# Hybrid layer step: S5 and LRU scans, gated mix, feed-forward network

A Trainium2 kernel in Tile, and a series of changes to it. Each change is traced through the code, then its result is given.

Weights are cut into `units`; in the part traced below, `fetch_to` loads each on SP into one of four "raw" slots, and `split_next` rounds it on ACT into a "wh" tile (`u["hi"]`) and subtracts on DVE into a "wl" tile (`u["lo"]`), three slots each. `mtile` multiplies three hi/lo products on PE into a "q" tile of [128, 1024] fp32, and the four "q" slots take up all eight PSUM banks of 2 KiB. The modulation weights of groups 1 and 2 are units made with `split=False`, which `mod_step` reads straight from "raw", accumulating eight steps in `mq[g]`. The kernel runs under `tc.manual_schedule()`; the Trainium skill's PSUM page states that the ScalarE, VectorE and GpSimd queues are strict FIFO and that matmuls start and complete in program order. A tile whose slot is still held therefore stops its engine's queue until earlier readers finish, and Tile supplies the semaphores.

## The inputs

The reference program's inputs, by name, type and shape:

~~~text
x_prompt: float32 [1, 128, 1024]
x_sample: float32 [1, 512, 1024]
c: float32 [1, 1024]
state_lru: float32 [1, 1, 2, 1024]
state_s5_re: float32 [1, 1, 2, 32, 64]
state_s5_im: float32 [1, 1, 2, 32, 64]
c_ctx: float32 [1024]
w_mod: float32 [1, 1024, 6144]
b_mod: float32 [1, 6144]
g_pre_mix: float32 [1, 1024]
g_post_mix: float32 [1, 1024]
g_pre_ffn: float32 [1, 1024]
g_post_ffn: float32 [1, 1024]
w_in: float32 [1, 1024, 2560]
conv_w: float32 [1, 4, 1024]
conv_b: float32 [1, 1024]
lru_w_r: float32 [1, 2, 16, 64, 64]
lru_b_r: float32 [1, 2, 1024]
lru_w_i: float32 [1, 2, 16, 64, 64]
lru_b_i: float32 [1, 2, 1024]
lru_lambda: float32 [1, 2, 1024]
s5_a_re: float32 [1, 2, 32, 64]
s5_a_im: float32 [1, 2, 32, 64]
s5_log_dt: float32 [1, 2, 32]
s5_b_re: float32 [1, 2, 32, 64, 16]
s5_b_im: float32 [1, 2, 32, 64, 16]
s5_c_re: float32 [1, 2, 32, 16, 64]
s5_c_im: float32 [1, 2, 32, 16, 64]
s5_d: float32 [1, 512]
s5_w_glu: float32 [1, 512, 512]
s5_b_glu: float32 [1, 512]
w_proj_lru: float32 [1, 1024, 1024]
w_proj_s5: float32 [1, 512, 1024]
w_gate: float32 [1, 1024, 2048]
b_gate: float32 [1, 2048]
w_out: float32 [1, 1024, 1024]
w_ff_in: float32 [1, 1024, 5632]
w_ff_out: float32 [1, 2816, 1024]
~~~

## The kernel

This version passes the check below. Parts that the changes do not touch are left out, as marked.

~~~python
import math
from collections import deque
from contextlib import ExitStack
import concourse.bass as bass
import concourse.tile as tile
from concourse import mybir
from concourse.masks import make_identity
from concourse._compat import with_exitstack
F32 = mybir.dt.float32
F32R = mybir.dt.float32r
AF = mybir.ActivationFunctionType
ALU = mybir.AluOpType
PSUM = bass.MemoryType.PSUM
DRAM = bass.MemoryType.DRAM
D = 1024
KD = D // 128
NP = 128
NS = 512
T = NP + NS
HT = T // 2
TW = 648
TS = T + 2
GRID_W = 64
NCH = 81
# ... lines 25 to 28 left out
DFF = 2816
KFF = DFF // 128
EPS = 1e-6
DBG = {}
@with_exitstack
def hybrid_step_kernel(ctx: ExitStack, tc: tile.TileContext, A, y_prompt, y_sample, o_lru, o_re, o_im):
    nc = tc.nc
    PE, ACT, DVE, POOL, SP = nc.tensor, nc.scalar, nc.vector, nc.gpsimd, nc.sync
    ctx.enter_context(tc.manual_schedule())
    cp = ctx.enter_context(tc.tile_pool(name="const", bufs=1, side="left"))
    wp = ctx.enter_context(tc.tile_pool(name="weights", bufs=3, side="left"))
    hp = ctx.enter_context(tc.tile_pool(name="hn", bufs=2, side="left"))
    tp = ctx.enter_context(tc.tile_pool(name="tok", bufs=20, side="left"))
    psm = tc.tile_pool(name="ps", bufs=4, space=PSUM)
    ps = psm.__enter__()
    dp = ctx.enter_context(tc.tile_pool(name="dram", bufs=1, space=DRAM))
    def tt(out, a, b, op, eng=None):
        (eng or DVE).tensor_tensor(out=out, in0=a, in1=b, op=op)
    def act(out, in_, func, **kw):
        ACT.activation(out=out, in_=in_, func=func, **kw)
    def mm(out, lhsT, rhs, start, stop):
        PE.matmul(out, lhsT=lhsT, rhs=rhs, start=start, stop=stop, skip_group_check=True)
    def psq(name):
        return ps.tile([128, 1024], F32, tag="q", name=name)
    def ttile(name, shape=(128, TW), dt=F32, pool=None):
        return (pool or tp).tile(list(shape), dt, tag="t", name=name)
# ... lines 55 to 67 left out
    def bg_mark(name):
        bg.append((0.0, name))
    def dump(name, ap):
        if name in DBG:
            SP.dma_start(out=DBG[name], in_=ap)
    ident = cp.tile([128, 128], F32, name="ident")
    make_identity(nc, ident)
    halfpi = cp.tile([128, 1], F32, name="halfpi")
    POOL.memset(halfpi, math.pi / 2)
    def transpose(out, in_):
        k = in_.shape[0]
        PE.transpose(out, in_, ident[0:k, 0:k])
    def warm(func):
        act(cp.tile([128, 2], F32, tag="shift", bufs=2, name="warm")[:, 0:1], halfpi, func)
    def keep_busy(n, src=None):
        q = psq("busy")
        src = ident if src is None else src
        for _ in range(n):
            transpose(q[0:src.shape[-1], 0:128], src)
    units = []
    state = {"fetched": 0, "split": 0, "cap": 2}
    def unit(src, shape, split=True):
        units.append({"src": src, "shape": list(shape), "split": split})
        return len(units) - 1
    def fetch_to(n):
        while state["fetched"] < min(n, state["cap"]):
            u = units[state["fetched"]]
            pool, tag, bufs = u.get("rawpool", (wp, "raw", 4))
            u["raw"] = pool.tile(u["shape"], F32, tag=tag, bufs=bufs, name="raw")
            SP.dma_start(out=u["raw"], in_=u["src"])
            state["fetched"] += 1
    def split_next(eng=None, lo_eng=None, late=None):
        while state["split"] < len(units):
            i = state["split"]
            u = units[i]
            state["split"] += 1
            if not u["split"]:
                continue
            fetch_to(i + 1)
            pool, bufs = u.get("pool", (wp, 3))
            u["hi"] = pool.tile(u["shape"], F32R, tag="wh", bufs=bufs, name="wh")
            u["lo"] = pool.tile(u["shape"], F32R, tag="wl", bufs=bufs, name="wl")
            if eng is None:
                act(u["hi"], u["raw"], AF.Copy)
            else:
                eng.tensor_copy(out=u["hi"], in_=u["raw"])
            if late is None:
                tt(u["lo"], u["raw"], u["hi"], ALU.subtract, lo_eng)
            else:
                late.append(lambda: tt(u["lo"], u["raw"], u["hi"], ALU.subtract))
            fetch_to(i + 5)
            return True
        return False
    def use(i, ahead=2, eng=None):
        while True:
            done = [j for j in range(state["split"], len(units)) if units[j]["split"]]
            nxt = done[0] if done else len(units)
            n_ahead = sum(units[j]["split"] for j in range(i + 1, nxt))
            if nxt > i and (n_ahead >= ahead or not done):
                break
            split_next(eng)
        return units[i]["hi"], units[i]["lo"]
    def split_act(hi, lo, src, hi_eng="act", lo_eng=None):
        if hi_eng == "act":
            act(hi, src, AF.Copy)
        else:
            hi_eng.tensor_copy(out=hi, in_=src)
        tt(lo, src, hi, ALU.subtract, lo_eng)
    def mtile(q, w, x, ks, first=True, last=True, halves=(0, 1), ht=HT):
        n = len(ks)
        for a, k in enumerate(ks):
            wh, wl = w[a]
            xh, xl = x[k]
            for b, (ww, xx) in enumerate(((wh, xh), (wh, xl), (wl, xh))):
                for h in halves:
                    e = xx.shape[-1] if h else ht
                    mm(q[:, 512 - ht + h * ht:512 - ht + e], ww, xx[:, h * ht:e],
                       first and a == 0 and b == 0, last and a == n - 1 and b == 2)
    def wblocks(i, n=KD, c0=0, ahead=2, eng=None):
        hi, lo = use(i, ahead, eng)
        return [(hi[:, k, c0:c0 + 128], lo[:, k, c0:c0 + 128]) for k in range(n)]
    def colmajor(w, c0, n=128):
        return w[:, c0:c0 + n].rearrange("(k p) c -> p k c", p=128)
    w_in, w_gate, w_mod = A["w_in"][0], A["w_gate"][0], A["w_mod"][0]
    w_plru, w_ps5, w_out = A["w_proj_lru"][0], A["w_proj_s5"][0], A["w_out"][0]
    w_ffi, w_ffo, w_glu = A["w_ff_in"][0], A["w_ff_out"][0], A["s5_w_glu"][0]
    U_XS = [unit(colmajor(w_in, 2048 + m * 128), (128, KD, 128)) for m in range(4)]
    U_G, U_MOD = [], {1: [], 2: []}
    def mod_units(g, k):
        for a in range(2):
            c0 = g * 2048 + a * 1024
            U_MOD[g].append(unit(w_mod[k * 128:(k + 1) * 128, c0:c0 + 1024], (128, 1024), split=False))
    GO = [m for m in range(16) if m != 7] + [7]
    for m in range(15):
        U_G.append(unit(colmajor(w_gate, GO[m] * 128), (128, KD, 128)))
        if 6 <= m < 14:
            mod_units(1, m - 6)
    U_XA, U_GA = [], []
    U_GLU = None
    for c in range(0, 8, 2):
        for j in range(2):
            U_XA.append(unit(colmajor(w_in, (c + j) * 128), (128, KD, 128)))
        for j in range(2):
            U_GA.append(unit(colmajor(w_in, 1024 + (c + j) * 128), (128, KD, 128)))
            if c + j == 1:
                U_GLU = [unit(w_glu[:, m * 256:m * 256 + 256].rearrange("(k p) c -> p k c", p=128), (128, 4, 256))
                         for m in range(2)]
    U_G.append(unit(colmajor(w_gate, GO[15] * 128), (128, KD, 128)))
    U_PS = [unit(w_ps5[:, m * 256:m * 256 + 256].rearrange("(k p) c -> p k c", p=128), (128, 4, 256))
            for m in range(4)]
    NP1, KP = 3, 6
    U_PL, U_WO = {}, []
    items = [("a", m) for m in range(NP1)] + [("f", NP1), ("b", 0)] + [("f", m) for m in range(NP1 + 1, 8)]
    for j, (part, m) in enumerate(items + [("o", k) for k in range(8)]):
        if 2 <= j < 10:
            mod_units(2, j - 2)
        if part == "o":
            U_WO.append(unit(w_out[m * 128:(m + 1) * 128, :], (128, 1024)))
        elif part == "f":
            U_PL[part, m] = unit(colmajor(w_plru, m * 128), (128, KD, 128))
        elif part == "a":
            U_PL[part, m] = unit(w_plru[0:KP * 128, m * 128:(m + 1) * 128].rearrange("(k p) c -> p k c", p=128),
                                 (128, KP, 128))
        else:
            U_PL[part, m] = unit(w_plru[KP * 128:, 0:NP1 * 128].rearrange("(k p) c -> p k c", p=128),
                                 (128, KD - KP, NP1 * 128))
    U_FI = []
    for m in range(KFF):
        U_FI.append([unit(colmajor(w_ffi, c), (128, KD, 128), split=m < 3) for c in (m * 128, DFF + m * 128)])
    U_FO = [[unit(w_ffo[b * 256:(b + 1) * 256, h * 512:(h + 1) * 512].rearrange("(k p) c -> p k c", p=128),
                  (128, 2, 512)) for b in range(KFF // 2)] for h in range(2)]
    s5p = tc.tile_pool(name="s5", bufs=1, side="right")
    s5 = s5p.__enter__()
    stp = tc.tile_pool(name="start", bufs=1, side="right")
# ... lines 202 to 205 left out
    lr = st.tile([64, N5], F32, name="lr")
    li = st.tile([64, N5], F32, name="li")
    ldt = st.tile([64, 1], F32, name="ldt")
# ... lines 209 to 211 left out
    def htile(name, dt, n):
        return hp.tile([128, KD * TS], dt, tag="H", name=name)[:, 0:n]
# ... lines 214 to 218 left out
    def b_load():
        for i, nm in enumerate(("s5_b_re", "s5_b_im", "s5_b_re")):
            ACT.dma_start(out=br[:, i, :], in_=A[nm][0].rearrange("d g p h -> (d g) (p h)"))
    rows = ttile("rows")
    vrow, h0row, srow, brow = rows[:, 0:128], rows[0:64, 128:256], rows[0:16, 256:384], rows[0:56, 384:512]
    POOL.dma_start(out=brow[0:48], in_=A["b_mod"][0].rearrange("(k p) -> k p", p=128))
    POOL.dma_start(out=brow[48:56], in_=A["g_pre_mix"][0].rearrange("(k p) -> k p", p=128))
    VOFF = {}
    off = 0
    DVE.memset(vrow, 0.0)
    for name, n in (("g_pre_ffn", 8), ("conv_w", 32), ("conv_b", 8), ("s5_d", 4),
                    ("s5_b_glu", 4), ("b_gate", 16), ("lru_b_r", 16), ("lru_b_i", 16), ("lru_lambda", 16)):
        src = A[name][0]
        if len(src.shape) == 2:
            src = src.rearrange("a (k p) -> (a k) p", p=128)
        else:
            src = src.rearrange("(k p) -> k p", p=128)
        POOL.dma_start(out=vrow[off:off + n], in_=src)
        VOFF[name] = off
        off += n
    POOL.dma_start(out=srow, in_=A["state_lru"][0, 0].rearrange("d (k p) -> (d k) p", p=128))
    POOL.dma_start(out=h0row[0:32], in_=A["state_s5_re"][0, 0].rearrange("d (g a) p -> (d g) (a p)", a=2))
    POOL.dma_start(out=h0row[32:64], in_=A["state_s5_im"][0, 0].rearrange("d (g a) p -> (d g) (a p)", a=2))
    wm, wmg = {}, []
    def wm_load(a, k, tag):
        if tag == "gp1":
            if not wmg:
                wmg.append(s5.tile([128, 4, 1024], F32, tag="gp1", name="wmg"))
            t = wmg[0][:, k % 4]
        else:
            t = wp.tile([128, 1024], F32, tag=tag, bufs=4 if tag == "raw" else 3, name="wm")
        SP.dma_start(out=t, in_=w_mod[k * 128:(k + 1) * 128, a * 1024:(a + 1) * 1024])
        wm[a, k] = t
# ... lines 252 to 254 left out
    cst = cp.tile([128, KD, 32], F32, name="cst")
# ... lines 256 to 263 left out
    dt = st.tile([64, 1], F32, name="dt")
    act(dt, ldt, AF.Exp)
    rr = st.tile([64, 12, N5], F32, name="rr")
    (R_LRD, R_LID, R_N, R_RED, R_SIN, R_COS, R_MAG, R_ARE, R_AIM, R_DEN, R_T, R_U) = range(12)
    def R(i):
        return rr[:, i, :]
# ... lines 270 to 275 left out
    def b_layout(i):
        q = psq("q_b")
        for h in range(H5):
            transpose(q[:, h * 64:(h + 1) * 64], brv[:, h, i:i + 2, :])
        qv = q.rearrange("p (h d g) -> p d g h", d=2, g=32)
        late_b.append(lambda d: act(B2[i][d], qv[:, d], AF.Copy) if i else DVE.tensor_copy(out=B2[i][d], in_=qv[:, d]))
    DVE.tensor_scalar(out=R(R_LID), in0=li, scalar1=dt, scalar2=None, op0=ALU.mult)
    MAGIC = 12582912.0
# ... lines 284 to 290 left out
    PIF = 3.1415925
    DVE.tensor_scalar(out=R(R_RED), in0=R(R_RED), scalar1=PIF, scalar2=-PIF, op0=ALU.min, op1=ALU.max)
    ss = st.tile([128, 16], F32, name="ss")
# ... lines 294 to 308 left out
    dup = st.tile([64, 4, 2, N5], F32, name="dup")
    def rows_factor():
# ... lines 311 to 325 left out
        for i, src in enumerate((R_ARE, R_AIM, R_MAG, R_COS)):
            DVE.tensor_copy(out=dup[:, i], in_=R(src).unsqueeze(1).to_broadcast([64, 2, N5]))
    PR = s5.tile([128, 9, 96], F32, name="PR")
    PI = s5.tile([128, 9, 96], F32, name="PI")
    AX = s5.tile([128, 2, 2, 32], F32, name="AX")
    fst = ttile("fst")
    FST = fst[:, 0:192].rearrange("p (a b) -> p a b", a=2)
    FIS = fst[:, 192:256]
    FX = fst[:, 256:320].rearrange("p (a b) -> p a b", a=2)
    MX = fst[:, 320:448].rearrange("p (a b g) -> p a b g", a=2, b=2)
    qas = st.tile([128, 4, 64], F32, name="qas")
    def signed_pair(dst, src):
        DVE.tensor_scalar(out=dst[:, 0, :], in0=src, scalar1=-1.0, scalar2=None, op0=ALU.mult)
        DVE.tensor_copy(out=dst[:, 1, :], in_=src)
    def tables():
        for i in range(4):
            dst = (PR[:, 1], PI[:, 1], FST[:, 0], FST[:, 1])[i]
            DVE.tensor_copy(out=dst[:, 0:64], in_=qas[:, i])
            for a in range(2):
# ... lines 345 to 347 left out
        DVE.tensor_copy(out=FIS[64:128], in_=FST[64:128, 1, 0:64])
        signed_pair(AX[:, 0], PI[:, 1, 64:96])
        signed_pair(FX, FST[:, 1, 64:96])
    BB = s5.tile([128, 65, H5], F32, name="BB")
    POOL.memset(BB[:, 64], 0.0)
    Gt = []
    bn, gtmp = [], []
    def bn_make(d):
        Gt.append(s5.tile([128, 2, 16, 8, H5], F32, tag=f"gp{d}", name=f"Gt{d}"))
        t = ttile(f"bn{d}")[:, 0:512].rearrange("p (r g h) -> p r g h", r=2, h=H5)
        v = [B2[i][d].rearrange("p (g a) h -> p g a h", a=2) for i in range(2)]
        DVE.tensor_copy(out=t[0:64, 0], in_=v[0][0:64, :, 0, :])
        DVE.tensor_copy(out=t[64:128, 0], in_=v[1][64:128, :, 1, :])
        DVE.tensor_copy(out=t[0:64, 1], in_=v[1][0:64, :, 0, :])
        DVE.tensor_copy(out=t[64:128, 1], in_=v[0][64:128, :, 1, :])
        bn.append(t)
        if d == 0:
            gtmp.extend(ttile(f"gtmp{i}")[:, 0:512] for i in range(2))
    def dsl(d):
        return slice(16 * d, 16 * d + 16)
    def cmul(d, dst, src, re, imx):
        s = dsl(d)
        g0, g1 = [g.rearrange("p (r g h) -> p r g h", r=2, h=H5) for g in gtmp]
        tt(g0, src, re[:, s].unsqueeze(1).unsqueeze(3).to_broadcast([128, 2, 16, H5]), ALU.mult)
        tt(g1, src[:, ::-1], imx[:, :, s].unsqueeze(3).to_broadcast([128, 2, 16, H5]), ALU.mult)
        tt(dst, g0, g1, ALU.add)
    def gslot(d, k):
        return Gt[d][:, :, :, k if d else 7 - k, :]
    def bb_make(d):
        s = slice(32 * d, 32 * d + 32)
        o = BB[:, s]
        t = gtmp[0].rearrange("p (g h) -> p g h", h=H5)
        tt(o, B2[0][d], FST[:, 0, s].unsqueeze(2).to_broadcast([128, 32, H5]), ALU.mult)
        tt(t, B2[1][d], FIS[:, s].unsqueeze(2).to_broadcast([128, 32, H5]), ALU.mult)
        tt(o, o, t, ALU.add)
    def powers(lo_, n):
        def bc(t):
            return t[:, lo_:lo_ + 1, :].to_broadcast([128, n, 96])
        r_in, i_in = PR[:, 1:1 + n], PI[:, 1:1 + n]
        r_o, i_o = PR[:, lo_ + 1:lo_ + 1 + n], PI[:, lo_ + 1:lo_ + 1 + n]
        t0, t1 = [t[:, 0:n * 96].rearrange("p (a b) -> p a b", b=96) for t in gtmp]
        tt(t0, r_in, bc(PR), ALU.mult)
        tt(t1, i_in, bc(PI), ALU.mult)
        tt(r_o, t0, t1, ALU.subtract)
        tt(t0, r_in, bc(PI), ALU.mult)
        tt(t1, i_in, bc(PR), ALU.mult)
        tt(i_o, t0, t1, ALU.add)
    bg.append((2.5, tables))
    for d in range(2):
        bg.append((1.2, lambda d=d: bn_make(d)))
        bg.append((2.1, lambda d=d: cmul(d, gslot(d, 0), bn[d], FST[:, 0, 64:96], FX)))
        for k in range(1, 8):
            bg.append((2.1, lambda d=d, k=k: cmul(d, gslot(d, k), gslot(d, k - 1), PR[:, 1, 64:96], AX[:, 0])))
        bg_mark(f"G{d}")
    for lo_, n in ((1, 1), (2, 2), (4, 4)):
        bg.append((1.0 + 0.7 * n, lambda lo_=lo_, n=n: powers(lo_, n)))
    def step_factor():
        re, im = PR[:, 8, 64:96], PI[:, 8, 64:96]
        signed_pair(AX[:, 1], im)
        for o, v in ((MX[:, 0, 0], re), (MX[:, 0, 1], AX[:, 1, 0]), (MX[:, 1, 0], im), (MX[:, 1, 1], re)):
            DVE.tensor_copy(out=o, in_=v)
    bg.append((1.2, step_factor))
    V = cp.tile([128, 128], F32, name="V")
    h0 = cp.tile([128, 16], F32, name="h0")
    bmt = cp.tile([128, 56], F32, name="bmt")
    s0 = s5.tile([128, 2, 32], F32, name="s0")
    def vec(name, i):
        o = VOFF[name] + i
        return V[:, o:o + 1]
    modT = cp.tile([128, 3, 4, 4, 2], F32, name="modT")
    mod0 = cp.tile([128, 2, KD, 2], F32, name="mod0")
    def mod0_step(a, k, q):
        for j in range(4):
            mm(q[32 * j:32 * j + 32, 0:256], cst[:, k, :], wm[a, k][:, j * 256:(j + 1) * 256],
               k == 0, k == KD - 1)
    def mod0_done(a, q, fill=None):
# ... lines 424 to 430 left out
        tt(mod0[:, a].rearrange("p (j b) s -> p b j s", b=2),
           q2[:, 0:256].rearrange("p (b j s) -> p b j s", b=2, j=4)[:, :, :, 0:2],
           bmt[:, a * 8:a * 8 + 8].rearrange("p (j b) -> p b j", b=2).unsqueeze(3).to_broadcast([128, 2, 4, 2]),
           ALU.add)
    gsc = dp.tile([2, 2, 1024], F32, name="gsc")
    mq = {}
    def mod_step(g, k, w):
        if k == 0:
            mq[g] = psq("q_m")
        for j in range(4):
            mm(mq[g][32 * j:32 * j + 32, 0:512], cst[:, k, :],
               w[j // 2][:, (j % 2) * 512:(j % 2) * 512 + 512], k == 0, k == KD - 1)
    def mod_pre(g):
        bm, gx = ttile("bm")[:, 0:512], ttile("gx")[:, 0:512]
        DVE.memset(bm, 0.0)
        DVE.memset(gx, 0.0)
        j0, nm = ((0, "g_post_mix"), (2, "g_post_ffn"))[g - 1]
        for s in range(2):
            r = 32 * j0 + s
            o = g * 2048 + j0 * 512
            SP.dma_start(out=bm[r:r + 33:32], in_=A["b_mod"][0, o:o + 1024].rearrange("(j c) -> j c", j=2))
            SP.dma_start(out=gx[r:r + 33:32], in_=A[nm][0].rearrange("(j c) -> j c", j=2))
        return bm, gx
    def mod_row(g):
        row = ttile("mrow")[:, 0:512]
        act(row, mq[g][:, 0:512], AF.Copy)
        return row
    def mod_done(g, pre=None, row=None):
        row = mod_row(g) if row is None else row
        q2 = psq("q_m2")
        for b in range(4):
            transpose(q2[:, b * 128:(b + 1) * 128], row[:, b * 128:(b + 1) * 128])
        tt(modT[:, g], q2[:, 0:512].rearrange("p (b j s) -> p b j s", b=4, j=4)[:, :, :, 0:2],
           bmt[:, g * 16:(g + 1) * 16].rearrange("p (j b) -> p b j", b=4).unsqueeze(3).to_broadcast([128, 4, 4, 2]),
           ALU.add)
        if g:
# ... lines 467 to 469 left out
            for j in range(2):
                r = 32 * ((g - 1) * 2 + j)
                SP.dma_start(out=gsc[g - 1, :, j * 512:(j + 1) * 512], in_=gx[r:r + 2])
    def mod_raw(g, k):
        fetch_to(U_MOD[g][2 * k + 1] + 1)
        return [units[U_MOD[g][2 * k + a]]["raw"] for a in range(2)]
# ... lines 476 to 485 left out
    def rows_columns():
        q = psq("q_a")
        for i in range(4):
            transpose(q[:, i * 64:(i + 1) * 64], dup[:, i].rearrange("r a p -> r (a p)"))
        DVE.tensor_copy(out=qas.rearrange("p a b -> p (a b)"), in_=q[:, 0:256])
# ... lines 491 to 518 left out
    sc = cp.tile([128, 2, KD, 2], F32, name="sc")
    sh = cp.tile([128, 2, KD, 2], F32, name="sh")
# ... lines 521 to 556 left out
    sp = cp.tile([128, 2, 16], F32, name="sp")
    lam = V[:, VOFF["lru_lambda"]:VOFF["lru_lambda"] + 16]
    elam = sp[:, 0]
    def softplus_exp():
        act(elam, lam, AF.Abs)
        act(elam, elam, AF.Exp, scale=-1.0)
# ... lines 563 to 578 left out
    P0 = s5.tile([128, 64, H5], F32, name="P0")
    Q0 = s5.tile([128, 64, H5], F32, name="Q0")
    cr = st.tile([128, 8, 3, N5], F32, name="cr")
# ... lines 582 to 592 left out
    Ud = dp.tile([G5, H5, 8, NCH], F32, name="Ud")
    U = [ttile(f"U{i}") for i in range(4)]
    def Ug(g):
        return U[g // 8][:, (g % 8) * NCH:(g % 8 + 1) * NCH]
    def shift(q, bias=None, eng=None):
        b = cp.tile([128, 2], F32, tag="shift", bufs=2, name="shift")
        if eng is DVE:
            DVE.tensor_copy(out=b, in_=q[:, 832:834])
        elif bias is None:
            act(b, q[:, 832:834], AF.Copy)
        else:
            act(b, q[:, 832:834], AF.Identity, bias=bias)
        return b
    def seg_act(out, q, func, b):
        for s, (lo_, hi_) in enumerate(((0, NP), (NP, T))):
            act(out[:, lo_:hi_], q[:, 192 + lo_:192 + hi_], func, bias=b[:, s:s + 1])
# ... lines 609 to 617 left out
    def u_load(m):
        for j in range(8):
            SP.dma_start(out=U[m][16 * j:16 * j + 16].rearrange("h (g c) -> h g c", c=NCH),
                         in_=Ud[8 * m:8 * m + 8, :, j, :].rearrange("g h c -> h g c"))
    xq = [psq(f"q_xs{m}") for m in range(2)]
    qm = psq("q_m")
    for k in range(KD):
        for m in range(2):
            w = [(units[U_XS[m]]["hi"][:, k], units[U_XS[m]]["lo"][:, k])]
            mtile(xq[m], w, hn, [k], first=k == 0, last=k == KD - 1, halves=(0,))
        mod0_step(0, k, qm)
        if k == 3:
# ... lines 630 to 637 left out
    xq.append(psq("q_xs2"))
    mtile(xq[2], w2, hn, range(KD), halves=(0,))
    softplus_exp()
    bg_run(4)
    for m in range(2):
        mtile(xq[m], wblocks(U_XS[m], ahead=0), hn, range(KD), halves=(1,))
        if m == 0:
            split_next()
        bg_run(2.4 + 1.0 * m)
        if m:
            u_load(m - 1)
        xs_out(m, xq[m])
    mtile(xq[2], w2, hn, range(KD), halves=(1,))
    w = wblocks(U_XS[3])
    bg_run(2.4)
    u_load(1)
    xs_out(2, xq[2])
    q = psq("q_xs")
    mtile(q, w, hn, range(KD))
    bg_run(6.6)
    u_load(2)
    xs_out(3, q)
    c_tables()
    stp.__exit__(None, None, None)
    fp = tc.tile_pool(name="scan", bufs=1, side="right")
    fpool = fp.__enter__()
    F = fpool.tile([128, 2, 32, 82], F32, name="F")
    gd = dp.tile([16, 128, T], F32, name="gd")
    def gate_job(m, pool=None):
        q = psq("q_g")
        mtile(q, wblocks(U_G[m]), hn, range(KD))
        g = ttile("gate", pool=pool)
        seg_act(g, q, AF.Sigmoid, shift(q, vec("b_gate", GO[m])))
        if pool is None:
            ACT.dma_start(out=gd[GO[m]], in_=g[:, 0:T])
        return g[:, 0:T]
    def state_stage(d):
        bmt = {}
        def prep(p):
            q = psq("q_bt")
            for e in range(2):
                for ri in range(2):
                    transpose(q[:, (e * 2 + ri) * 128:(e * 2 + ri + 1) * 128],
                              Gt[d][:, ri, 2 * p + e].rearrange("p j h -> p (j h)"))
            b = ttile("bmt")
            act(b[:, 0:512], q[:, 0:512], AF.Copy)
# ... lines 684 to 687 left out
        for lo_, n in ((0, 6), (6, 6), (12, 4)):
            q = psq("q_s")
            for gp in range(lo_, lo_ + n):
                p, e = divmod(gp, 2)
                for ri in range(2):
                    for a in range(2):
                        o = (e * 2 + ri) * 128 + a * 64
                        c = ri * 512 + (gp - lo_) * NCH
                        mm(q[64 * a:64 * a + 64, c:c + NCH], bmt[p][:, o:o + 64], Ug(2 * gp + a), True, True)
                if e and p < 6:
                    prep(p + 2)
            bg_run(2.6 if n == 6 else 1.6)
# ... lines 700 to 713 left out
    def scan_setup():
        DVE.memset(F[:, :, :, 0:1], 0.0)
        DVE.tensor_copy(out=F[:, :, :, 17], in_=s0)
    t1 = fpool.tile([128, 2, 32, 2], F32, name="sc1")
    t2 = fpool.tile([128, 2, 32, 2], F32, name="sc2")
    def scan_step(c):
# ... lines 720 to 725 left out
        if n == 1:
            t = t1.rearrange("p a g c -> p (a g c)").rearrange("p (a b g) -> p a b g", a=2, b=2)
            h, o = Hc[:, :, :, 0], Hn[:, :, :, 0]
            tt(t, h.unsqueeze(1).to_broadcast([128, 2, 2, 32]), MX, ALU.mult)
            tt(o, o, t[:, :, 0], ALU.add)
            tt(o, o, t[:, :, 1], ALU.add)
            return
        a, b = t1[:, :, :, 0:n], t2[:, :, :, 0:n]
        re = PR[:, 8, 64:96].unsqueeze(1).unsqueeze(3).to_broadcast([128, 2, 32, n])
        im = AX[:, 1].unsqueeze(3).to_broadcast([128, 2, 32, n])
        tt(a, Hc, re, ALU.mult)
        tt(b, Hc[:, ::-1], im, ALU.mult)
        tt(Hn, Hn, a, ALU.add)
        tt(Hn, Hn, b, ALU.add)
    def p_step(d, k, ab):
        a, b = [t[:, 0:512].rearrange("p (g h) -> p g h", h=H5) for t in ab]
        s = slice(32 * d, 32 * d + 32)
        tt(a, P0[:, s], PR[:, k, s].unsqueeze(2).to_broadcast([128, 32, H5]), ALU.mult)
        tt(b, Q0[:, s], PI[:, k, s].unsqueeze(2).to_broadcast([128, 32, H5]), ALU.mult)
        tt(Pt[d][:, :, k - 1 if d else 8 - k, :], a, b, ALU.subtract)
    Kd = dp.tile([G5, 32, 15 * H5], F32, name="Kd")
    dmask = s5.tile([128, 8, H5], F32, name="dmask")
    dcol = s5.tile([128, 8], F32, name="dcol")
# ... lines 749 to 757 left out
    def k_stage(qi):
        q = psq("q_k")
        def each(f):
            for j in range(4):
                f(q[32 * j:32 * j + 32], 4 * qi + j)
        def bb(g):
            return BB[:, g:g + 2].rearrange("p g h -> p (g h)")
# ... lines 765 to 771 left out
        ACT.dma_start(out=Kd[4 * qi:4 * qi + 4].rearrange("g p x -> (g p) x"), in_=kt)
    def y_load(ct, half):
        tk = ttile("tk")
        g0 = 8 * ct + 4 * half
# ... lines 776 to 782 left out
    def p_start(d):
        Pt.append(s5.tile([128, 32, 8, H5], F32, tag=f"gp{d}", name=f"Pt{d}"))
        if d == 0:
            pab.extend(ttile(f"pab{i}") for i in range(2))
    GB = 6.2
# ... lines 788 to 894 left out
    nl = cp.tile([128, 2, 8], F32, name="nl")
    SEG = ((0, NP, 0), (131, NS, NP))
    def lru_xa(c):
        q = psq("q_xa")
        mtile(q, wblocks(U_XA[c]), hn, range(KD))
        return q
# ... lines 901 to 933 left out
    def lru_ga(c, ahead=2):
        q = psq("q_ga")
        mtile(q, wblocks(U_GA[c], ahead=ahead), hn, range(KD))
        return q
    def lru_gelu(c, q):
        g = ttile("gel")[:, 0:T]
        seg_act(g, q, AF.Gelu_apprx_tanh, shift(q))
        gel[c] = g
    def lru_raw(c, q):
        g = ttile("gel")[:, 0:T]
        seg_act(g, q, AF.Identity, shift(q))
        gel[c] = g
    DI = [(d, i) for d in range(2) for i in range(2)]
    def lru_gates(c):
        u, uh, ul, wh, wl = fr[c]
        r = {}
        for d, i in DI:
            q = psq("q_gl")
            a = 2 * d + i
            for b, (ww, xx) in enumerate(((wh, uh), (wl, uh), (wh, ul))):
                for h in range(2):
                    mm(q[:, 190 + 322 * h:190 + 322 * (h + 1)], ww[:, a], xx[:, 322 * h:322 * (h + 1)],
                       b == 0, b == 2)
            t = ttile("ri", pool=lp)[:, 0:644]
            act(t, q[:, 190:834], AF.Sigmoid, bias=vec(("lru_b_r", "lru_b_i")[i], d * 8 + c))
            r[d, i] = t
        bk[c] = r
    def lru_iu(c):
        u = fr.pop(c)[0]
        for d in range(2):
            tt(bk[c][d, 1], bk[c][d, 1], u, ALU.mult)
    def lru_decay(cs, between=None, then=None):
        ta = {}
        for c in cs:
            for d in range(2):
                ta[c, d] = ttile("ta", pool=lp)[:, 0:644]
                act(ta[c, d], bk[c][d, 0], AF.Tanh, scale=sp[:, 0, d * 8 + c:d * 8 + c + 1])
        if between:
            between()
        for c in cs:
            for d in range(2):
                act(bk[c][d, 0], bk[c][d, 0], AF.Exp, scale=sp[:, 1, d * 8 + c:d * 8 + c + 1])
        if then:
            then()
        for c in cs:
            for d in range(2):
                t = ta[c, d]
                act(t, t, AF.Sqrt)
        return ta
    def lru_drive(ta, cs):
        for c in cs:
            for d in range(2):
                t = ta[c, d]
                DVE.scalar_tensor_tensor(out=t, in0=bk[c][d, 0], scalar=1.0, in1=t, op0=ALU.add, op1=ALU.mult)
                tt(bk[c][d, 1], bk[c][d, 1], t, ALU.mult)
    def lru_scan(c):
        r = bk.pop(c)
        h = [ttile("hh", pool=lp) for d in range(2)]
        for d in range(2):
            for p0, n, o in SEG:
                ini = h0[:, d * 8 + c:d * 8 + c + 1] if o else 0.0
                ov, av, bv = h[d][:, o:o + n], r[d, 0][:, p0:p0 + n], r[d, 1][:, p0:p0 + n]
                if d:
                    ov, av, bv = ov[:, ::-1], av[:, ::-1], bv[:, ::-1]
                DVE.tensor_tensor_scan(out=ov, data0=av, data1=bv, initial=ini, op0=ALU.mult, op1=ALU.add)
        DVE.tensor_copy(out=nl[:, 0, c:c + 1], in_=h[0][:, NP - 1:NP])
        DVE.tensor_copy(out=nl[:, 1, c:c + 1], in_=h[1][:, 0:1])
        hf, hb = h[0][:, 0:T], h[1][:, 0:T]
        tt(hf, hf, hb, ALU.add)
        bk[c] = hf
    def lru_mul(c):
        tt(bk[c], bk[c], gel.pop(c), ALU.mult)
    def lru_split(c):
        hf = bk.pop(c)
        yh = ttile(f"yah{c}", dt=F32R, pool=lp)[:, 0:T]
        yl = ttile(f"yal{c}", dt=F32R, pool=lp)[:, 0:T]
        act(yh, hf, AF.Copy)
        tt(yl, hf, yh, ALU.subtract)
        ya.append((yh, yl))
        dump(f"ya{c}", hf)
# ... lines 1014 to 1037 left out
    lpool = tc.tile_pool(name="lru", bufs=27, side="right")
    lp = lpool.__enter__()
    lps.append(lp)
    for i in range(2):
        lw.append(lp.tile([128, 4, 128], F32, tag=f"lw{i}", bufs=1, name=f"lw{i}"))
        DVE.memset(lw[i], 0.0)
        lw_fetch(i)
    for ct in range(4):
        v = vs[ct]
        vh = ttile(f"vsh{ct}", dt=F32R, pool=lp)[:, 0:T]
        vl = ttile(f"vsl{ct}", dt=F32R, pool=lp)[:, 0:T]
        DVE.tensor_copy(out=vh, in_=v[:, 0:T])
        tt(vl, v[:, 0:T], vh, ALU.subtract)
# ... lines 1051 to 1068 left out
    for c in range(2, 8, 2):
# ... lines 1070 to 1083 left out
        gq = [lru_ga(c)]
        def front():
            lru_iu(c - 2)
            lru_iu(c - 1)
            for j in range(2):
                lru_ul(c + j)
            for j in range(2):
                lru_w(c + j)
            gq.append(lru_ga(c + 1, ahead=1))
        def s5_split():
            for m, g in enumerate(yf):
# ... lines 1095 to 1098 left out
                ys.append((yh, yl))
            split_next()
        if c < 6:
            ta = lru_decay((c - 2, c - 1), front, split_next)
        else:
            ta = lru_decay((c - 2, c - 1), None, lambda: [front(), s5_split()])
        lru_drive(ta, (c - 2, c - 1))
        if c > 2:
            lru_split(c - 4)
            lru_split(c - 3)
        for j in range(2):
            (lru_gelu if c < 6 else lru_raw)(c + j, gq[j])
        warm(AF.Sigmoid)
    gate_t = {}
    gate_job(15)
    def gate_load(m):
        gate_t[m] = ttile("gld")[:, 0:T]
        POOL.dma_start(out=gate_t[m], in_=gd[m])
    mp = []
    def ps5(m):
        q = psq("q_p5")
        mtile(q, wblocks(U_PS[m // 2], 4, (m % 2) * 128, ahead=0), ys, range(4))
        t = gate_t.pop(8 + m)
        tt(t, q[:, 192:832], t, ALU.mult)
        mp.append(t)
    def pl_mm(q, part, m, ks, first=True, last=True):
        hi, lo = use(U_PL[part, 0 if part == "b" else m], 0)
        c0, k0 = (m * 128, KP) if part == "b" else (0, 0)
        w = [(hi[:, k - k0, c0:c0 + 128], lo[:, k - k0, c0:c0 + 128]) for k in ks]
        mtile(q, w, ya, ks, first, last)
    pl1 = []
    def pl_first(m):
        q = psq("q_pl")
        pl_mm(q, "a", m, range(KP))
        act(plp[:, m], q[:, 192:832], AF.Copy)
    split_next()
    lru_gates(6)
    lru_gates(7)
    for m in range(8, 14):
        gate_load(m)
    lru_scan(4)
    lru_scan(5)
    lru_mul(4)
    lru_mul(5)
    plp = htile("plp", F32, KD * T).rearrange("p (m t) -> p m t", m=8)
    gts = htile("gts", F32, KD * T).rearrange("p (m t) -> p m t", m=8)
    for m in range(8):
        POOL.dma_start(out=gts[:, m], in_=gd[m])
    split_next()
    ps5(0)
    lru_iu(6)
    lru_iu(7)
    gate_load(14)
    gate_load(15)
    ps5(1)
    ta = lru_decay((6, 7), None, lambda: [lru_split(4), lru_split(5)])
    ps5(2)
    split_next()
    ps5(3)
    lru_drive(ta, (6, 7))
    for c in (6, 7):
        act(gel[c], gel[c], AF.Gelu_apprx_tanh)
    ps5(4)
    split_next()
    ps5(5)
    lru_scan(6)
    split_next()
    ps5(6)
    lru_scan(7)
    ps5(7)
    lru_mul(6)
    lru_mul(7)
    split_next()
    mod_step(2, 0, mod_raw(2, 0))
    pl_first(0)
    lru_split(6)
    lru_split(7)
    mt = {}
    def mix_add(m):
        tt(mp[m], pt[m], mp[m], ALU.add, POOL)
        dump(f"m{m}", mp[m])
    def mix_split(m):
        if m == 7:
            mix_add(m)
        mh = ttile(f"mh{m}", dt=F32R)[:, 0:T]
        ml = ttile(f"ml{m}", dt=F32R)[:, 0:T]
        act(mh, mp[m], AF.Copy)
        tt(ml, mp[m], mh, ALU.subtract)
        mt[m] = (mh, ml)
    pt = {}
    for j, (part, m) in enumerate(items):
        if j:
            split_next()
            if j < 8:
                mod_step(2, j, mod_raw(2, j))
            if part == "a":
                pl_first(m)
            elif part == "b":
                for i in range(NP1):
                    q = psq("q_pl")
                    pl_mm(q, "b", i, range(KP, KD))
                    tt(plp[:, i], q[:, 192:832], plp[:, i], ALU.add)
                    tt(plp[:, i], plp[:, i], gts[:, i], ALU.mult)
                    pt[i] = plp[:, i]
                    mix_add(i)
            else:
                q = psq("q_pl")
                pl_mm(q, "f", m, range(KD))
                pt[m] = gts[:, m] if m < 7 else ttile("t7")[:, 0:T]
                tt(pt[m], q[:, 192:832], gts[:, m], ALU.mult)
                if m < 7:
                    mix_add(m)
                for i in {NP1 + 1: (NP1,), NP1 + 2: (0, 1), NP1 + 3: (2, 4), NP1 + 4: (5,)}.get(m, ()):
                    mix_split(i)
        if j == 2:
            q = psq("q_nl")
            transpose(q[0:16, 0:128], nl.rearrange("p d k -> p (d k)"))
            nlo = ttile("nlo", pool=lp)
            DVE.tensor_copy(out=nlo[0:16, 0:128], in_=q[0:16, 0:128])
            SP.dma_start(out=o_lru[0, 0].rearrange("d (k p) -> (d k) p", p=128), in_=nlo[0:16, 0:128])
        if j == 3:
            pre2 = mod_pre(2)
    mix_split(6)
    fetch_to(state["split"] + 4)
    lpool.__exit__(None, None, None)
    wop = tc.tile_pool(name="wo", bufs=5, side="right")
    wo = wop.__enter__()
    for k in range(3, 8):
        units[U_WO[k]]["pool"] = (wo, 5)
    for k in range(6, 8):
        units[U_WO[k]]["rawpool"] = (wo, "x1", 2)
    G1 = [wo.tile([128, D], F32, tag=f"G1{s}", bufs=1, name=f"G1{s}") for s in range(2)]
    x1d = dp.tile([5, 128, D], F32, name="x1d")
    hn2h = htile("hn2h", F32R, KD * T).rearrange("p (k t) -> p k t", k=KD)
    hn2l = htile("hn2l", F32R, KD * T).rearrange("p (k t) -> p k t", k=KD)
    st2 = cp.tile([128, 5, 4], F32, name="st2")
    xr = {}
    def x_load(i):
        t = wo.tile([128, D], F32, tag="xr", bufs=2, name="xr")
        src = A["x_prompt"][0] if i == 0 else A["x_sample"][0, (i - 1) * 128:i * 128, :]
        SP.dma_start(out=t, in_=src)
        xr[i] = t
    def rstd(o, eng_sum):
        DVE.tensor_scalar(out=o, in0=eng_sum, scalar1=1.0 / D, scalar2=EPS, op0=ALU.mult, op1=ALU.add)
        DVE.reciprocal(out=o, in_=o)
        act(o, o, AF.Sqrt)
    xn2 = {}
    def wo_mm(i, mid):
        q = psq("q_wo")
        tok = slice(128 * i, 128 * i + 128)
        for k in range(KD):
# ... lines 1250 to 1255 left out
            for b, (xx, ww) in enumerate(((mh, wh), (ml, wh), (mh, wl))):
                for h in range(2):
                    mm(q[:, h * 512:(h + 1) * 512], xx[:, tok], ww[:, h * 512:(h + 1) * 512],
                       k == 0 and b == 0, k == KD - 1 and b == 2)
        return q
    def wo_evac(i, q):
        s = min(i, 1)
        x1 = wo.tile([128, D], F32, tag="x1", bufs=2, name="x1")
        act(x1, q, AF.Square, accum_out=st2[:, i, 0:1])
        rstd(st2[:, i, 1:2], st2[:, i, 0:1])
        DVE.scalar_tensor_tensor(out=x1, in0=q, scalar=st2[:, i, 1:2], in1=G1[s], op0=ALU.mult, op1=ALU.mult)
        tt(x1, x1, xr.pop(i), ALU.add)
        SP.dma_start(out=x1d[i], in_=x1)
        dump(f"x1_{i}", x1)
        w = wo.tile([128, D], F32, tag="xw", bufs=2, name="xw")
# ... lines 1271 to 1274 left out
    def hn2_tile(i):
        s = min(i, 1)
        tok = slice(128 * i, 128 * i + 128)
        w = xn2.pop(i)
        q = psq("q_x2")
        for k in range(KD):
# ... lines 1281 to 1289 left out
    for i in range(5):
        mid = {7: lambda: hn2_tile(i - 1)} if i else {3: lambda: mix_split(7)}
        if i == 4:
            mid[3] = lambda: [split_next(lo_eng=(DVE, POOL, POOL)[j]) for j in range(3)]
        q = wo_mm(i, mid)
        if i == 4:
# ... lines 1296 to 1312 left out
    ffq = {}
    def ff_mm(j, halves=(0, 1)):
        m, i = divmod(j, 2)
        if j not in ffq:
# ... lines 1317 to 1333 left out
    NTP, NAH = 17, 2
    fpl = tc.tile_pool(name="ff", bufs=KFF - NTP + 2 * NAH, side="right")
    fpool = fpl.__enter__()
    bpl = tc.tile_pool(name="sums", bufs=1, side="right")
    bp = bpl.__enter__()
    KH = KD // 2
    lo_t, hi_t = slice(0, HT), slice(HT, T)
    Th = bp.tile([128, 3, KH, HT], F32R, name="Th")
    Tl = bp.tile([128, 3, KH, HT], F32R, name="Tl")
    def raws(m):
        fetch_to(U_FI[m][1] + 1)
        return [units[u]["raw"] for u in U_FI[m]]
    def sums(m):
        ra, rb = raws(m)
        s12 = bp.tile([128, 2, KH, 128], F32, tag="s12", bufs=1, name="s12")
        s34 = bp.tile([128, 2, KH, 128], F32, tag="s34", bufs=1, name="s34")
# ... lines 1350 to 1354 left out
    def wsplit(src, small=False):
        hi, lo = [bp.tile([128, KH, 128], F32R, tag=t, bufs=2, name=t) if small
                  else wp.tile([128, KD, 128], F32R, tag=t, name=t) for t in (("qh", "ql") if small else ("wh", "wl"))]
# ... lines 1358 to 1361 left out
    def prod(o, w, x, first=True):
        for k in range(KH):
            for b, (ww, xx) in enumerate(((w[0], x[0]), (w[0], x[1]), (w[1], x[0]))):
                mm(o[:, 0:HT], ww[:, k], xx[:, k], first and k == 0 and b == 0, k == KH - 1 and b == 2)
# ... lines 1366 to 1385 left out
    def t3_split():
        for k in range(KH):
            act(Th[:, 2, k], tk[k][1][:, 0], AF.Copy)
            tt(Tl[:, 2, k], tk[k][1][:, 0], Th[:, 2, k], ALU.subtract)
    def t4_split():
        for k in range(KH):
            act(hn2h[:, k, hi_t], tk[k][1][:, 1], AF.Copy)
            tt(hn2l[:, k, hi_t], tk[k][1][:, 1], hn2h[:, k, hi_t], ALU.subtract)
# ... lines 1394 to 1406 left out
    psm = tc.tile_pool(name="banks", bufs=8, space=PSUM)
    pb = psm.__enter__()
    def bank(name):
        return pb.tile([128, 512], F32, tag="b", name=name)
    B11, B21, B22 = [[h[:, k0:k0 + KH, t] for h in (hn2h, hn2l)] for k0, t in ((0, lo_t), (KH, lo_t), (KH, hi_t))]
    T1, T2, T3 = [(Th[:, j], Tl[:, j]) for j in range(3)]
    T4 = [h[:, 0:KH, hi_t] for h in (hn2h, hn2l)]
    def act_split(m, pool):
        s = acts[m]
        hi, lo = [ttile(f"a{n}{m}", (128, TW if pool is tp else T), F32R, pool)[:, 0:T] for n in "hl"]
        act(hi, s, AF.Copy)
        tt(lo, s, hi, ALU.subtract)
        acts[m] = (hi, lo)
    for m in range(3, KFF):
        more = m + 1 < KFF
        X, Y, Z = [bank(f"ff{n}") for n in "XYZ"]
        m1, m5, u2, u3 = [bp.tile([128, HT], F32, tag=n, name=n) for n in ("m1", "m5", "u2", "u3")]
# ... lines 1424 to 1469 left out
    opl = tc.tile_pool(name="ffo", bufs=20, side="right")
    opool = opl.__enter__()
    st3 = cp.tile([128, 5, 4], F32, name="st3")
# ... lines 1473 to 1480 left out
    NB = KFF // 2
# ... lines 1482 to 1499 left out
    def f_half(i):
        s = min(i, 1)
        junk = ttile("junk")[:, 0:512]
        act(junk, acc0[i], AF.Square, accum_out=st3[:, i, 0:1])
        tt(f0[i], acc0[i], G2[s][:, 0:512], ALU.mult)
# ... lines 1505 to 1509 left out
    LAST = 3
# ... lines 1511 to 1540 left out
_INS = ['x_prompt', 'x_sample', 'c', 'state_lru', 'state_s5_re', 'state_s5_im', 'c_ctx', 'w_mod', 'b_mod',
# ... lines 1542 to 1545 left out
_OUTS = [(1, 128, 1024), (1, 512, 1024), (1, 1, 2, 1024), (1, 1, 2, 32, 64), (1, 1, 2, 32, 64)]
def kernel(**inputs):
# ... lines 1548 to 1552 left out
    for name in _INS:
        a = np.ascontiguousarray(inputs[name])
        arrays[f"in_{name}"] = a
        aps[name] = nc.dram_tensor(f"in_{name}", a.shape, mybir.dt.from_np(a.dtype), kind="ExternalInput").ap()
    outs = [nc.dram_tensor(f"out_{i}", list(s), F32, kind="ExternalOutput").ap() for i, s in enumerate(_OUTS)]
# ... lines 1558 to 1562 left out
~~~

## The check

Each version is built for the chip and then run in the instruction-level simulator with its race detector on. The run must end, and the outputs must be finite and agree with the reference within bounds. A version can fail by a data race (a PSUM bank conflict among them), a semaphore race, a deadlock, NaN or inf, wrong values, a read of memory that it has not written, or a refusal by the build. The simulator fills memory that was never written with NaN and refuses most reads of bytes that still belong to an earlier tile. Tile gives a tile its slot at its first write; tiles of one tag take their slots in the order in which the code first writes them, while other ready work may be reordered; a deadlock over slots is found when the kernel is built.

## Change 1, to the kernel above

~~~diff
--- before.py
+++ after.py
@@ -173,14 +173,17 @@
                 U_GLU = [unit(w_glu[:, m * 256:m * 256 + 256].rearrange("(k p) c -> p k c", p=128), (128, 4, 256))
                          for m in range(2)]
     U_G.append(unit(colmajor(w_gate, GO[15] * 128), (128, KD, 128)))
-    U_PS = [unit(w_ps5[:, m * 256:m * 256 + 256].rearrange("(k p) c -> p k c", p=128), (128, 4, 256))
-            for m in range(4)]
+    U_PS = []
+    for m in range(4):
+        if m == 3:
+            mod_units(2, 0)
+        U_PS.append(unit(w_ps5[:, m * 256:m * 256 + 256].rearrange("(k p) c -> p k c", p=128), (128, 4, 256)))
     NP1, KP = 3, 6
     U_PL, U_WO = {}, []
     items = [("a", m) for m in range(NP1)] + [("f", NP1), ("b", 0)] + [("f", m) for m in range(NP1 + 1, 8)]
     for j, (part, m) in enumerate(items + [("o", k) for k in range(8)]):
-        if 2 <= j < 10:
-            mod_units(2, j - 2)
+        if j in (1, 2, 3, 4, 6, 7, 8):
+            mod_units(2, len(U_MOD[2]) // 2)
         if part == "o":
             U_WO.append(unit(w_out[m * 128:(m + 1) * 128, :], (128, 1024)))
         elif part == "f":
@@ -663,9 +666,12 @@
     fpool = fp.__enter__()
     F = fpool.tile([128, 2, 32, 82], F32, name="F")
     gd = dp.tile([16, 128, T], F32, name="gd")
-    def gate_job(m, pool=None):
+    def gate_mm(m):
         q = psq("q_g")
         mtile(q, wblocks(U_G[m]), hn, range(KD))
+        return q
+    def gate_job(m, pool=None, q=None):
+        q = gate_mm(m) if q is None else q
         g = ttile("gate", pool=pool)
         seg_act(g, q, AF.Sigmoid, shift(q, vec("b_gate", GO[m])))
         if pool is None:
@@ -1109,8 +1115,8 @@
         for j in range(2):
             (lru_gelu if c < 6 else lru_raw)(c + j, gq[j])
         warm(AF.Sigmoid)
+    gq15 = gate_mm(15)
     gate_t = {}
-    gate_job(15)
     def gate_load(m):
         gate_t[m] = ttile("gld")[:, 0:T]
         POOL.dma_start(out=gate_t[m], in_=gd[m])
@@ -1118,9 +1124,13 @@
     def ps5(m):
         q = psq("q_p5")
         mtile(q, wblocks(U_PS[m // 2], 4, (m % 2) * 128, ahead=0), ys, range(4))
-        t = gate_t.pop(8 + m)
-        tt(t, q[:, 192:832], t, ALU.mult)
-        mp.append(t)
+        mp.append(ttile("mp")[:, 0:T])
+        act(mp[m], q[:, 192:832], AF.Copy)
+        tt(mp[m], mp[m], plp[:, NP1 + m] if m < 8 - NP1 else gate_t.pop(8 + m), ALU.mult, POOL)
+    steps = iter(range(8))
+    def step():
+        k = next(steps)
+        mod_step(2, k, mod_raw(2, k))
     def pl_mm(q, part, m, ks, first=True, last=True):
         hi, lo = use(U_PL[part, 0 if part == "b" else m], 0)
         c0, k0 = (m * 128, KP) if part == "b" else (0, 0)
@@ -1133,25 +1143,31 @@
         act(plp[:, m], q[:, 192:832], AF.Copy)
     split_next()
     lru_gates(6)
+    gate_job(15, q=gq15)
     lru_gates(7)
-    for m in range(8, 14):
-        gate_load(m)
     lru_scan(4)
     lru_scan(5)
     lru_mul(4)
     lru_mul(5)
     plp = htile("plp", F32, KD * T).rearrange("p (m t) -> p m t", m=8)
     gts = htile("gts", F32, KD * T).rearrange("p (m t) -> p m t", m=8)
+    for m in range(8 - NP1):
+        POOL.dma_start(out=plp[:, NP1 + m], in_=gd[8 + m])
+    gate_load(13)
+    gate_load(14)
     for m in range(8):
-        POOL.dma_start(out=gts[:, m], in_=gd[m])
+        ACT.dma_start(out=gts[:, m], in_=gd[m])
     split_next()
-    ps5(0)
     lru_iu(6)
     lru_iu(7)
-    gate_load(14)
-    gate_load(15)
-    ps5(1)
-    ta = lru_decay((6, 7), None, lambda: [lru_split(4), lru_split(5)])
+    def front():
+        split_next()
+        ps5(0)
+        ps5(1)
+        lru_split(4)
+        lru_split(5)
+    ta = lru_decay((6, 7), None, front)
+    step()
     ps5(2)
     split_next()
     ps5(3)
@@ -1160,16 +1176,18 @@
         act(gel[c], gel[c], AF.Gelu_apprx_tanh)
     ps5(4)
     split_next()
+    step()
     ps5(5)
+    gate_load(15)
     lru_scan(6)
+    ps5(6)
     split_next()
-    ps5(6)
+    ps5(7)
     lru_scan(7)
-    ps5(7)
     lru_mul(6)
     lru_mul(7)
+    step()
     split_next()
-    mod_step(2, 0, mod_raw(2, 0))
     pl_first(0)
     lru_split(6)
     lru_split(7)
@@ -1188,9 +1206,9 @@
     pt = {}
     for j, (part, m) in enumerate(items):
         if j:
+            if part in "af" and j < 7:
+                step()
             split_next()
-            if j < 8:
-                mod_step(2, j, mod_raw(2, j))
             if part == "a":
                 pl_first(m)
             elif part == "b":
@@ -1201,6 +1219,7 @@
                     tt(plp[:, i], plp[:, i], gts[:, i], ALU.mult)
                     pt[i] = plp[:, i]
                     mix_add(i)
+                mix_split(NP1)
             else:
                 q = psq("q_pl")
                 pl_mm(q, "f", m, range(KD))
@@ -1208,7 +1227,7 @@
                 tt(pt[m], q[:, 192:832], gts[:, m], ALU.mult)
                 if m < 7:
                     mix_add(m)
-                for i in {NP1 + 1: (NP1,), NP1 + 2: (0, 1), NP1 + 3: (2, 4), NP1 + 4: (5,)}.get(m, ()):
+                for i in {NP1 + 1: (0, 1), NP1 + 2: (2, 4), NP1 + 3: (5,), NP1 + 4: (6,)}.get(m, ()):
                     mix_split(i)
         if j == 2:
             q = psq("q_nl")
@@ -1218,7 +1237,6 @@
             SP.dma_start(out=o_lru[0, 0].rearrange("d (k p) -> (d k) p", p=128), in_=nlo[0:16, 0:128])
         if j == 3:
             pre2 = mod_pre(2)
-    mix_split(6)
     fetch_to(state["split"] + 4)
     lpool.__exit__(None, None, None)
     wop = tc.tile_pool(name="wo", bufs=5, side="right")
~~~

The change regroups the U_PS and group-2 modulation units, adds step(), stages gates 8–12 in plp, evacuates ps5 through ACT and POOL, and repositions and adds split_next() calls. Two things are to be checked: whether the four PSUM "q" slots suffice while front()'s leading split_next() waits for a "wh" slot, and whether each plp gate row stays intact until its ps5 multiply has read it.

U_PS[1], U_PS[2] and U_PS[3] hold the three "wh" slots once `ps5(1)` has finished with U_PS[0]. The `split_next()` that opens `front()` splits `("a", 0)`; its `act(u["hi"], u["raw"], AF.Copy)` needs U_PS[1]'s slot, which the matmuls of `ps5(2)` and `ps5(3)` release. Behind that copy on ACT stand the evacuations `act(mp[m], q[:, 192:832], AF.Copy)` for m = 0 and 1. PE fills "q" with m = 0, m = 1, `q_m` from the first `step()`, and m = 2. `ps5(3)` asks for a fifth slot of four. It waits for ACT to empty m = 0, ACT waits for "wh", and "wh" waits for `ps5(3)`.

Rows 3 to 7 of `plp` hold gates 8 to 12, while `pl_first` and part "b" write rows 0 to 2, so the gates stay intact.

A second fault lies later: seven splits, U_PS[2] to `("b", 0)`, now stand between `gate_mm(15)` and the item loop, so at `j == 3` the split of `("f", 6)` waits for three "b" products behind `q_m` and an unread item tile. PE stops at `ps5(3)` first.

Verdict: it deadlocks.

Result: the version deadlocked.

~~~text
DeadlockException: Deadlock detected!
Tile q_p5_4960 (needed by I-4961, InstMatmult from kernel.py::50) is waiting for a slot of tag 'q' of pool 'ps' (bufs=4); all of that tag's slots are held by q_m_4917, q_p5_4849, q_p5_4877, q_p5_4922.
Tile raw_4847 (needed by I-4848, InstDMACopy from kernel.py::97) is waiting for a slot of tag 'raw' (without tag= or offset=, a tile's tag is its name) of pool 'weights' (bufs=4); all of that tag's slots are held by raw_4698, raw_4821, raw_4823, raw_4825.
Tile wh_4843 (needed by I-4845, InstActivation from kernel.py::48) is waiting for a slot of tag 'wh' (without tag= or offset=, a tile's tag is its name) of pool 'weights' (bufs=3); all of that tag's slots are held by wh_4640, wh_4694, wh_4817.
[cut]
~~~

## Change 2, to the kernel above

~~~diff
--- before.py
+++ after.py
@@ -173,14 +173,17 @@
                 U_GLU = [unit(w_glu[:, m * 256:m * 256 + 256].rearrange("(k p) c -> p k c", p=128), (128, 4, 256))
                          for m in range(2)]
     U_G.append(unit(colmajor(w_gate, GO[15] * 128), (128, KD, 128)))
-    U_PS = [unit(w_ps5[:, m * 256:m * 256 + 256].rearrange("(k p) c -> p k c", p=128), (128, 4, 256))
-            for m in range(4)]
+    U_PS = []
+    for m in range(4):
+        if m == 3:
+            mod_units(2, 0)
+        U_PS.append(unit(w_ps5[:, m * 256:m * 256 + 256].rearrange("(k p) c -> p k c", p=128), (128, 4, 256)))
     NP1, KP = 3, 6
     U_PL, U_WO = {}, []
     items = [("a", m) for m in range(NP1)] + [("f", NP1), ("b", 0)] + [("f", m) for m in range(NP1 + 1, 8)]
     for j, (part, m) in enumerate(items + [("o", k) for k in range(8)]):
-        if 2 <= j < 10:
-            mod_units(2, j - 2)
+        if j in (1, 2, 3, 4, 6, 7, 8):
+            mod_units(2, len(U_MOD[2]) // 2)
         if part == "o":
             U_WO.append(unit(w_out[m * 128:(m + 1) * 128, :], (128, 1024)))
         elif part == "f":
@@ -663,9 +666,12 @@
     fpool = fp.__enter__()
     F = fpool.tile([128, 2, 32, 82], F32, name="F")
     gd = dp.tile([16, 128, T], F32, name="gd")
-    def gate_job(m, pool=None):
+    def gate_mm(m):
         q = psq("q_g")
         mtile(q, wblocks(U_G[m]), hn, range(KD))
+        return q
+    def gate_job(m, pool=None, q=None):
+        q = gate_mm(m) if q is None else q
         g = ttile("gate", pool=pool)
         seg_act(g, q, AF.Sigmoid, shift(q, vec("b_gate", GO[m])))
         if pool is None:
@@ -1109,8 +1115,8 @@
         for j in range(2):
             (lru_gelu if c < 6 else lru_raw)(c + j, gq[j])
         warm(AF.Sigmoid)
+    gq15 = gate_mm(15)
     gate_t = {}
-    gate_job(15)
     def gate_load(m):
         gate_t[m] = ttile("gld")[:, 0:T]
         POOL.dma_start(out=gate_t[m], in_=gd[m])
@@ -1118,9 +1124,13 @@
     def ps5(m):
         q = psq("q_p5")
         mtile(q, wblocks(U_PS[m // 2], 4, (m % 2) * 128, ahead=0), ys, range(4))
-        t = gate_t.pop(8 + m)
-        tt(t, q[:, 192:832], t, ALU.mult)
-        mp.append(t)
+        mp.append(ttile("mp")[:, 0:T])
+        act(mp[m], q[:, 192:832], AF.Copy)
+        tt(mp[m], mp[m], plp[:, NP1 + m] if m < 8 - NP1 else gate_t.pop(8 + m), ALU.mult, POOL)
+    steps = iter(range(8))
+    def step():
+        k = next(steps)
+        mod_step(2, k, mod_raw(2, k))
     def pl_mm(q, part, m, ks, first=True, last=True):
         hi, lo = use(U_PL[part, 0 if part == "b" else m], 0)
         c0, k0 = (m * 128, KP) if part == "b" else (0, 0)
@@ -1133,43 +1143,50 @@
         act(plp[:, m], q[:, 192:832], AF.Copy)
     split_next()
     lru_gates(6)
+    gate_job(15, q=gq15)
     lru_gates(7)
-    for m in range(8, 14):
-        gate_load(m)
     lru_scan(4)
     lru_scan(5)
     lru_mul(4)
     lru_mul(5)
     plp = htile("plp", F32, KD * T).rearrange("p (m t) -> p m t", m=8)
     gts = htile("gts", F32, KD * T).rearrange("p (m t) -> p m t", m=8)
+    for m in range(8 - NP1):
+        POOL.dma_start(out=plp[:, NP1 + m], in_=gd[8 + m])
+    gate_load(13)
+    gate_load(14)
     for m in range(8):
-        POOL.dma_start(out=gts[:, m], in_=gd[m])
+        ACT.dma_start(out=gts[:, m], in_=gd[m])
     split_next()
-    ps5(0)
     lru_iu(6)
     lru_iu(7)
-    gate_load(14)
-    gate_load(15)
-    ps5(1)
-    ta = lru_decay((6, 7), None, lambda: [lru_split(4), lru_split(5)])
+    def front():
+        ps5(0)
+        ps5(1)
+        split_next()
+        lru_split(4)
+        lru_split(5)
+    ta = lru_decay((6, 7), None, front)
+    step()
     ps5(2)
+    ps5(3)
     split_next()
-    ps5(3)
     lru_drive(ta, (6, 7))
     for c in (6, 7):
         act(gel[c], gel[c], AF.Gelu_apprx_tanh)
     ps5(4)
     split_next()
+    step()
     ps5(5)
+    gate_load(15)
     lru_scan(6)
+    ps5(6)
+    ps5(7)
     split_next()
-    ps5(6)
     lru_scan(7)
-    ps5(7)
     lru_mul(6)
     lru_mul(7)
-    split_next()
-    mod_step(2, 0, mod_raw(2, 0))
+    step()
     pl_first(0)
     lru_split(6)
     lru_split(7)
@@ -1188,9 +1205,9 @@
     pt = {}
     for j, (part, m) in enumerate(items):
         if j:
+            if part in "af" and j < 7:
+                step()
             split_next()
-            if j < 8:
-                mod_step(2, j, mod_raw(2, j))
             if part == "a":
                 pl_first(m)
             elif part == "b":
@@ -1201,6 +1218,7 @@
                     tt(plp[:, i], plp[:, i], gts[:, i], ALU.mult)
                     pt[i] = plp[:, i]
                     mix_add(i)
+                mix_split(NP1)
             else:
                 q = psq("q_pl")
                 pl_mm(q, "f", m, range(KD))
@@ -1208,7 +1226,7 @@
                 tt(pt[m], q[:, 192:832], gts[:, m], ALU.mult)
                 if m < 7:
                     mix_add(m)
-                for i in {NP1 + 1: (NP1,), NP1 + 2: (0, 1), NP1 + 3: (2, 4), NP1 + 4: (5,)}.get(m, ()):
+                for i in {NP1 + 1: (0, 1), NP1 + 2: (2, 4), NP1 + 3: (5,), NP1 + 4: (6,)}.get(m, ()):
                     mix_split(i)
         if j == 2:
             q = psq("q_nl")
@@ -1218,7 +1236,6 @@
             SP.dma_start(out=o_lru[0, 0].rearrange("d (k p) -> (d k) p", p=128), in_=nlo[0:16, 0:128])
         if j == 3:
             pre2 = mod_pre(2)
-    mix_split(6)
     fetch_to(state["split"] + 4)
     lpool.__exit__(None, None, None)
     wop = tc.tile_pool(name="wo", bufs=5, side="right")
~~~

The change reorders the weight units, paces mod_step through step(), keeps some gates in plp, moves ps5 evacuation to ACT and POOL, and places three split_next() calls after pairs of ps5 calls. Two things are to be checked: whether every "raw" tile that step() fetches gets a slot without needing later work, and whether mq[2] and the ps5 tiles fit the four "q" slots while ACT waits on "wh".

The split of U_PS[2] fetches four units on, so the first modulation pair, U_PS[3] and `("a", 0)` fill the "raw" slots before `step()` 0. Step 1's pair takes slots left by U_PS[3] and step 0. Step 2's takes that of `("a", 0)` and one left by step 1 or by `("a", 1)`; those two splits wait on PE for `ps5(3)` and `ps5(5)`, ahead of step 2. Later pairs take slots from steps, or from splits whose "wh" slot is freed by matmuls, that stand earlier on PE. No step needs later work.

U_PS[3]'s copy waits for `ps5(1)`: two "q" tiles. ACT empties both before the `("a", 0)` copy waits for `ps5(3)`: `q_m`, m = 2 and 3. The `("a", 1)` copy waits for `ps5(5)`: `q_m`, m = 4 and 5. The `("a", 2)` copy follows the evacuation of m = 4 and waits for `ps5(7)`: `q_m`, m = 5, 6 and 7, exactly four. In part "b", the `("f", 6)` copy waits for three products, four tiles with `q_m`, and item 3's tile was read on DVE before that split's subtract. Every wait ends.

Verdict: it passes the check.

Result: the version passed the check.

## Change 3, to the kernel above

~~~diff
--- before.py
+++ after.py
@@ -173,14 +173,17 @@
                 U_GLU = [unit(w_glu[:, m * 256:m * 256 + 256].rearrange("(k p) c -> p k c", p=128), (128, 4, 256))
                          for m in range(2)]
     U_G.append(unit(colmajor(w_gate, GO[15] * 128), (128, KD, 128)))
-    U_PS = [unit(w_ps5[:, m * 256:m * 256 + 256].rearrange("(k p) c -> p k c", p=128), (128, 4, 256))
-            for m in range(4)]
+    U_PS = []
+    for m in range(4):
+        if m == 3:
+            mod_units(2, 0)
+        U_PS.append(unit(w_ps5[:, m * 256:m * 256 + 256].rearrange("(k p) c -> p k c", p=128), (128, 4, 256)))
     NP1, KP = 3, 6
     U_PL, U_WO = {}, []
     items = [("a", m) for m in range(NP1)] + [("f", NP1), ("b", 0)] + [("f", m) for m in range(NP1 + 1, 8)]
     for j, (part, m) in enumerate(items + [("o", k) for k in range(8)]):
-        if 2 <= j < 10:
-            mod_units(2, j - 2)
+        if j in (1, 2, 3, 4, 6, 7, 8):
+            mod_units(2, len(U_MOD[2]) // 2)
         if part == "o":
             U_WO.append(unit(w_out[m * 128:(m + 1) * 128, :], (128, 1024)))
         elif part == "f":
~~~

The change places the first group-2 modulation units before U_PS[3] and the others one or two items earlier, leaving the calls that consume them where they were. Two things are to be checked: whether the four "raw" slots let each split_next() get its weights while modulation tiles await mod_step, and whether PE can reach that mod_step within the four "q" slots while DVE evacuations wait behind a split.

The group-2 units keep their order k = 0 to 7, so `mod_raw` finds the right tiles. After the `("a", 0)` split, pairs 0 and 1 hold all four "raw" slots, and `("a", 1)` cannot load before `mod_step(2, 0)` reads pair 0. The same holds later: `("a", 2)`, `("f", 3)`, `("b", 0)`, `("f", 5)`, `("f", 6)` and `("f", 7)` wait for steps 1 to 6. The "wh" slot of each is freed by matmuls that precede that step on PE, and the weights these read come from splits that wait for earlier steps at most, so "q" is what remains to be checked.

While `("a", 1)` waits, DVE holds back the evacuations of m = 5, 6 and 7; m = 4 was read before. With `q_m` that is four, and step 0 issues. Step 1 is reached with m = 6, m = 7, `q_m` and `pl_first(0)`'s tile, four; step 2 with `q_m` and two `q_pl`. Step 3 is reached with `q_m`, two `q_pl` and `q_nl`, four; step 4 with `q_m` and item 3's tile; step 5 with `q_m` and three "b" tiles, four; step 6 with `q_m` and one. Each step frees the awaited "raw" slot.

Verdict: it passes the check.

Result: the version passed the check.

## Change 4, on top of change 2

~~~diff
--- before.py
+++ after.py
@@ -173,17 +173,14 @@
                 U_GLU = [unit(w_glu[:, m * 256:m * 256 + 256].rearrange("(k p) c -> p k c", p=128), (128, 4, 256))
                          for m in range(2)]
     U_G.append(unit(colmajor(w_gate, GO[15] * 128), (128, KD, 128)))
-    U_PS = []
-    for m in range(4):
-        if m == 3:
-            mod_units(2, 0)
-        U_PS.append(unit(w_ps5[:, m * 256:m * 256 + 256].rearrange("(k p) c -> p k c", p=128), (128, 4, 256)))
+    U_PS = [unit(w_ps5[:, m * 256:m * 256 + 256].rearrange("(k p) c -> p k c", p=128), (128, 4, 256))
+            for m in range(4)]
     NP1, KP = 3, 6
     U_PL, U_WO = {}, []
     items = [("a", m) for m in range(NP1)] + [("f", NP1), ("b", 0)] + [("f", m) for m in range(NP1 + 1, 8)]
     for j, (part, m) in enumerate(items + [("o", k) for k in range(8)]):
-        if j in (1, 2, 3, 4, 6, 7, 8):
-            mod_units(2, len(U_MOD[2]) // 2)
+        if 2 <= j < 10:
+            mod_units(2, j - 2)
         if part == "o":
             U_WO.append(unit(w_out[m * 128:(m + 1) * 128, :], (128, 1024)))
         elif part == "f":
@@ -1175,9 +1172,9 @@
     for c in (6, 7):
         act(gel[c], gel[c], AF.Gelu_apprx_tanh)
     ps5(4)
-    split_next()
     step()
     ps5(5)
+    split_next()
     gate_load(15)
     lru_scan(6)
     ps5(6)
~~~

The change restores the earlier order of the U_PS and group-2 modulation units and moves the split_next() after ps5(4) to after ps5(5). Two things are to be checked: whether each step() can get its mod_raw tiles from the four "raw" slots before the splits queued around it finish, and whether the moved split's "wh" wait leaves enough "q" slots for ps5(6) and ps5(7).

After the U_PS[2] split, "raw" holds U_PS[3], `("a", 0)`, `("a", 1)` and the first tile of pair 0. The second takes U_PS[3]'s slot, whose split waits for `ps5(1)`, ahead of step 0 on PE. `("a", 2)` and pair 1 take the slots of `("a", 0)` and step 0; the `("a", 0)` split waits for `ps5(3)`, ahead of step 1. `("f", 3)` and pair 2 take those of `("a", 1)` and step 1; `("b", 0)` and pair 3 those of `("a", 2)` and step 2. Later pairs likewise use the preceding step's slots and those of splits released by `pl_first` or item matmuls earlier on PE.

The `("a", 1)` copy waits for `ps5(5)` with `q_m`, m = 4 and 5 live, three of four "q" slots; step 1, in between, takes no new tile. ACT empties m = 4 and 5 before the moved `("a", 2)` copy, which waits for U_PS[3]'s "wh" slot. `ps5(6)` and `ps5(7)` need two slots beside `q_m`, so three are used. In part "b" three tiles and `q_m` make four, item 3's having been read already.

Verdict: it passes the check.

Result: the version passed the check.
